# A change to a kernel

A Trainium2 kernel in Tile. Each change is traced through the code before it is run; then its result is given, and at the end why.

## The inputs

From the reference program:

~~~python
D_MODEL = 1024
BATCH = 1
SEQ = 4096
DEPTH = 1
CHUNK = 64
D_MIX = D_MODEL
D_POOL = D_MIX // 2
D_RWKV = D_MIX - D_POOL
POOL_WINDOWS = (2, 4, 8, 16)
N_POOL_GROUPS = len(POOL_WINDOWS)
POOL_GROUP = D_POOL // N_POOL_GROUPS
HEAD_SIZE = 64
N_RWKV_HEADS = D_RWKV // HEAD_SIZE
DECAY_LORA = 64
ICLR_LORA = 64
RWKV_SPLITS = (D_RWKV, DECAY_LORA, D_RWKV, D_RWKV, ICLR_LORA, D_RWKV)
D_RWKV_SEG = sum(RWKV_SPLITS)
N_IN = 2 * D_POOL + D_RWKV_SEG
NORM_EPS = 1e-6
GN_EPS = 64e-5
L2_EPS = 1e-12
kernel_name = "hybrid_pool_rwkv7_adaln_block"
_first_inputs = setup_inputs
_narrow_inputs = setup_inputs
~~~

The reference program's inputs, by name, type and shape:

~~~text
x: float32 [1, 4096, 1024]
c: float32 [1, 1024]
w_ada: float32 [1, 1024, 3072]
b_ada: float32 [1, 3072]
norm_g: float32 [1, 1024]
w_in: float32 [1, 1024, 3200]
pool_w: float32 [1, 4, 128, 128]
pool_scale: float32 [1, 512]
mu_shift: float32 [1, 2176]
w0: float32 [1, 512]
w_up: float32 [1, 64, 512]
a0: float32 [1, 512]
a_up: float32 [1, 64, 512]
k_k: float32 [1, 512]
k_a: float32 [1, 512]
r_k: float32 [1, 512]
ln_w: float32 [1, 512]
ln_b: float32 [1, 512]
w_out: float32 [1, 1024, 1024]
final_g: float32 [1024]
~~~

## The kernel

This version passes the check below.

~~~python
import itertools
import math
from contextlib import ExitStack
import concourse.bass as bass
import concourse.tile as tile
from concourse import mybir
from concourse.masks import make_identity
from concourse._compat import with_exitstack
F32 = mybir.dt.float32
F32R = mybir.dt.float32r
F16 = mybir.dt.float16
I32 = mybir.dt.int32
AF = mybir.ActivationFunctionType
ALU = mybir.AluOpType
AX = mybir.AxisListType
PSUM = bass.MemoryType.PSUM
DRAM = bass.MemoryType.DRAM
P = 128
D = 1024
KT = D // P
NPAIR = 4
NH = 8
HS = 64
C = 64
NM_POOL = 8
NM_RWKV = 17
HALO = 32
NORM_EPS = 1e-6
GN_EPS = 64e-5
L2_EPS = 1e-12
EXP_HALF = math.exp(-0.5)
WINDOWS = (2, 4, 8, 16)
V_BADA = 0
V_NG = 24
V_PS = 32
V_MU = 36
V_W0 = 53
V_A0 = 57
V_KK = 61
V_KA = 65
V_RK = 69
V_LNW = 73
V_LNB = 77
NV = 81
@with_exitstack
def kernel_body(
    ctx: ExitStack,
    tc: tile.TileContext,
    x: bass.AP,
    xT: bass.AP,
    c: bass.AP,
    w_ada: bass.AP,
    vecs: bass.AP,
    w_in: bass.AP,
    w_uT: bass.AP,
    pool_w: bass.AP,
    lora_up: bass.AP,
    w_out: bass.AP,
    final_g: bass.AP,
    out: bass.AP,
):
    nc = tc.nc
    T = x.shape[0]
    TB1 = 512
    NB1 = T // TB1
    TB2 = 256
    NB2 = T // TB2
    NCH = TB2 // C
    NI = NCH * NH
    FS, FE, FT, FQ, FA, FB, FY = 2, 2, 12, 4, 3, 2, 2
    FI = [4] * 16
    PF = 0.6
    PRI = 400
    V, A, G, PE, SP = nc.vector, nc.scalar, nc.gpsimd, nc.tensor, nc.sync
    cpool = ctx.enter_context(tc.tile_pool(name="cpool", bufs=1))
    dram = ctx.enter_context(tc.tile_pool(name="dram", bufs=1, space=DRAM))
    hT_hi = dram.tile([KT, P, HALO + T], F16, tag="hhi", name="hT_hi")
    hT_lo = dram.tile([KT, P, HALO + T], F16, tag="hlo", name="hT_lo")
    wo_d = [dram.tile([KT, P, D], F32, tag=f"wo{i}", name=f"wo_d{i}") for i in range(2)]
    mixp_d = [dram.tile([P, NPAIR, TB1], F32, tag=f"mp{i}", name=f"mixp{i}") for i in range(NB1)]
    mixr_d = [dram.tile([P, NPAIR, TB1], F32, tag=f"mr{i}", name=f"mixr{i}") for i in range(NB1)]
    ident = cpool.tile([P, P], F32, name="ident")
    make_identity(nc, ident)
    nhalf = cpool.tile([P, 16], F32, name="nhalf")
    G.memset(nhalf, -0.5)
    vec = cpool.tile([P, NV], F32, name="vec")
    SP.dma_start(vec, vecs)
    up = cpool.tile([P, 512], F32, name="up")
    SP.dma_start(up, lora_up)
    def pow2_scale(pool, psp, am, n, name):
        mx = pool.tile([P, 8], F32, tag="p2_mx", name=f"{name}_mx")
        for j0 in range(0, n, 4):
            m = min(4, n - j0)
            pt = psp.tile([P, 512], F32, tag="misc", name=f"{name}_t{j0}")
            for j in range(m):
                PE.transpose(pt[:, j * P : (j + 1) * P], am[:, j0 + j : j0 + j + 1].to_broadcast([P, P]), ident)
            V.tensor_reduce(mx[:, j0 : j0 + m], pt[:, : m * P].rearrange("p (j m) -> p j m", j=m), axis=AX.X, op=ALU.max)
        V.tensor_scalar_max(mx[:, :n], mx[:, :n], 1e-30)
        eb = pool.tile([P, 8], I32, tag="p2_eb", name=f"{name}_eb")
        V.tensor_scalar(eb[:, :n], mx[:, :n].bitcast(I32), 0x7F800000, None, op0=ALU.bitwise_and)
        si = cpool.tile([P, 2 * n], I32, tag=f"{name}_si", name=f"{name}_si")
        V.tensor_scalar(si[:, 0:n], eb[:, :n], -1.0, float(268 << 23), op0=ALU.mult, op1=ALU.add)
        V.tensor_scalar(si[:, n : 2 * n], eb[:, :n], 1.0, float(-(14 << 23)), op0=ALU.mult, op1=ALU.add)
        return si.bitcast(F32)
    def split_w(hi, lo, raw, s):
        A.activation(hi, raw, AF.Identity, bias=0.0, scale=s)
        V.scalar_tensor_tensor(lo, raw, s, hi, op0=ALU.mult, op1=ALU.subtract)
    w2stack = ExitStack()
    w2pool = w2stack.enter_context(tc.tile_pool(name="w2pool", bufs=1))
    w2_hi, w2_lo = {}, {}
    x0 = [w2pool.tile([P, TB1], F32, tag=f"w2{'hl'[k % 2]}{13 + k // 2}", name=f"x0_{k}") for k in range(KT)]
    c1 = cpool.tile([P, NM_RWKV], F32, name="c1")
    c2 = cpool.tile([P, NM_RWKV], F32, name="c2")
    with ExitStack() as ph:
        st = ph.enter_context(tc.tile_pool(name="st", bufs=8))
        w1pool = ph.enter_context(tc.tile_pool(name="w1pool", bufs=1))
        sm = ph.enter_context(tc.tile_pool(name="sm1", bufs=2))
        wk = ph.enter_context(tc.tile_pool(name="wk1", bufs=2))
        psm = ph.enter_context(tc.tile_pool(name="psm1", bufs=2, space=PSUM))
        psp = ph.enter_context(tc.tile_pool(name="psp1", bufs=5, space=PSUM))
        ones = w1pool.tile([P, P], F32, name="ones")
        G.memset(ones, 1.0)
        cb = w1pool.tile([P, D], F32, name="cb")
        crow = w1pool.tile([P, D], F32, tag="junk", name="crow")
        SP.dma_start(crow[0:1], c)
        for j in range(2):
            pt = psm.tile([P, 512], F32, tag="misc", name=f"cb{j}")
            PE.matmul(pt, ones[0:1, :], crow[0:1, j * 512 : j * 512 + 512], start=True, stop=True)
            A.copy(cb[:, j * 512 : j * 512 + 512], pt)
        mod = w1pool.tile([P, 24], F32, name="mod")
        order = list(range(8, 16)) + list(range(0, 8)) + list(range(16, 24))
        junk = w1pool.tile([P, D], F32, tag="junk", name="junk")
        def ada(j):
            wt = st.tile([P, D], F32, tag="st", name=f"wada{j}")
            SP.dma_start(wt, w_ada[j * P : (j + 1) * P, :])
            V.tensor_tensor_reduce(
                out=junk, in0=wt, in1=cb, scale=1.0, scalar=0.0,
                op0=ALU.mult, op1=ALU.add, accum_out=mod[:, j : j + 1],
            )
        w1_hi = [w1pool.tile([P, KT, P], F16, tag=f"w1h{m}", name=f"w1h{m}") for m in range(NM_POOL)]
        w1_lo = [w1pool.tile([P, KT, P], F16, tag=f"w1l{m}", name=f"w1l{m}") for m in range(NM_POOL)]
        ez = w1pool.tile([P, 4], F32, name="ez")
        eu = w1pool.tile([P, 4], F32, name="eu")
        def prep_group(raws, his, los, name):
            n = len(raws)
            am = sm.tile([P, 8], F32, tag="am", name=f"{name}_am")
            for j, r in enumerate(raws):
                V.tensor_reduce(am[:, j : j + 1], r, axis=AX.XY, op=ALU.max, apply_absolute_value=True)
            sc = pow2_scale(sm, psm, am, n, name)
            for j, r in enumerate(raws):
                split_w(his[j], los[j], r, sc[:, j : j + 1])
            return sc
        def load_x(b, j):
            xt = st.tile([P, D], F32, tag="st", name=f"xt{b}_{j}")
            SP.dma_start(xt, x[b * TB1 + j * P : b * TB1 + (j + 1) * P, :])
            return xt
        def row_scale(b, ss):
            V.tensor_scalar(ss, ss, 1.0 / D, NORM_EPS, op0=ALU.mult, op1=ALU.add)
            rs = sm.tile([P, 4], F32, tag="rs", name=f"rs{b}")
            G.tensor_tensor(rs, ss, nhalf[:, :4], op=ALU.pow)
            pr = psm.tile([P, 512], F32, tag="misc", name=f"pr{b}")
            for j in range(4):
                PE.transpose(pr[:, j * P : (j + 1) * P], rs[:, j : j + 1].to_broadcast([P, P]), ident)
            rb = wk.tile([P, 512], F32, tag="rb", name=f"rb{b}")
            A.copy(rb, pr)
            return rb
        def rms(b, xs):
            ss = sm.tile([P, 4], F32, tag="ss", name=f"ss{b}")
            for j in range(4):
                xt = xs[j]
                A.activation(xt, xt, AF.Square, accum_out=ss[:, j : j + 1])
            return row_scale(b, ss)
        def hidden(b, rb, k):
            t0 = b * TB1
            hi = wk.tile([P, 512], F16, tag="hi", name=f"hi{b}_{k}", bufs=11)
            lo = wk.tile([P, 512], F16, tag="lo", name=f"lo{b}_{k}", bufs=11)
            gk, sk = gs_s[:, k : k + 1], shift_s[:, k : k + 1]
            if b == 0:
                xk = x0[k]
                A.activation(hi, xk, AF.Identity, bias=sk, scale=gk)
                V.tensor_scalar(xk, xk, gk, sk, op0=ALU.mult, op1=ALU.add)
                V.tensor_sub(lo, xk, hi)
            else:
                xk = wk.tile([P, 512], F32, tag="xk", name=f"xk{b}_{k}", bufs=5)
                SP.dma_start(xk, xT[k * P : (k + 1) * P, t0 : t0 + TB1])
                V.scalar_tensor_tensor(xk, xk, gk, rb, op0=ALU.mult, op1=ALU.mult)
                A.activation(hi, xk, AF.Identity, bias=sk, scale=1.0)
                V.scalar_tensor_tensor(lo, xk, sk, hi, op0=ALU.add, op1=ALU.subtract)
            SP.dma_start(hT_hi[k, :, HALO + t0 : HALO + t0 + TB1], hi)
            SP.dma_start(hT_lo[k, :, HALO + t0 : HALO + t0 + TB1], lo)
            return hi, lo
        zr, ur, pm = {}, {}, []
        def load_z(q):
            zr[q] = []
            for g in (2 * q, 2 * q + 1):
                raw = st.tile([P, KT, P], F32, tag="st", name=f"wz{g}")
                SP.dma_start(raw, w_in[4 + g])
                zr[q].append(raw)
        def prep_z(q):
            a = 4 + 2 * q
            sc = prep_group(zr[q], w1_hi[a : a + 2], w1_lo[a : a + 2], f"scz{q}")
            V.tensor_scalar_mul(ez[:, 2 * q : 2 * q + 2], sc[:, 2:4], 0.5)
        def scale_z(q):
            V.tensor_scalar_mul(ez[:, 2 * q : 2 * q + 2], ez[:, 2 * q : 2 * q + 2], i_h)
        def load_u(q):
            ur[q] = []
            for g in (2 * q, 2 * q + 1):
                wu = st.tile([P, D], F32, tag="st", name=f"wuT{g}")
                SP.dma_start(wu, w_uT[g])
                ur[q].append(wu)
        def prep_u(q):
            raws = []
            for g in (2 * q, 2 * q + 1):
                wu = ur[q][g - 2 * q]
                raw = st.tile([P, KT, P], F32, tag="st", name=f"wu{g}")
                for k2 in range(2):
                    pt = psm.tile([P, 512], F32, tag="misc", name=f"wup{g}_{k2}")
                    for k in range(4):
                        kt = 4 * k2 + k
                        PE.matmul(pt[:, k * P : (k + 1) * P], wu[:, kt * P : (kt + 1) * P], pw[:, g, :], start=True, stop=True)
                    A.copy(raw[:, 4 * k2 : 4 * k2 + 4, :], pt.rearrange("p (k m) -> p k m", k=4))
                raws.append(raw)
            a = 2 * q
            sc = prep_group(raws, w1_hi[a : a + 2], w1_lo[a : a + 2], f"scu{q}")
            V.tensor_mul(eu[:, a : a + 2], sc[:, 2:4], vec[:, V_PS + a : V_PS + a + 2])
        def scale_u(q):
            e = eu[:, 2 * q : 2 * q + 2]
            V.tensor_scalar_mul(e, e, i_h)
            V.tensor_mul(e, e, ez[:, 2 * q : 2 * q + 2])
        def load_x0(k):
            SP.dma_start(x0[k], xT[k * P : (k + 1) * P, 0:TB1])
            sq = wk.tile([P, TB1], F32, tag="tz", name=f"sq{k}", bufs=4)
            A.activation(sq, x0[k], AF.Square)
            if k == 0:
                pm.append(psm.tile([P, TB1], F32, tag="misc", name="pm"))
            PE.matmul(pm[0], ones, sq, start=(k == 0), stop=(k == KT - 1))
        def rms0():
            sb = wk.tile([P, TB1], F32, tag="tz", name="sb", bufs=4)
            A.copy(sb, pm[0])
            pt = psm.tile([P, 512], F32, tag="misc", name="sbt")
            for j in range(4):
                PE.transpose(pt[:, j * P : (j + 1) * P], sb[:, j * P : (j + 1) * P], ident)
            ss = sm.tile([P, 4], F32, tag="ss", name="ss0")
            V.tensor_copy(ss, pt.rearrange("p (j m) -> p j m", j=4)[:, :, 0])
            rb = row_scale(0, ss)
            pm.append(rb)
        pw = w1pool.tile([P, 4, P], F32, name="pw")
        def load_pw():
            SP.dma_start(pw, pool_w)
        shift_s = w1pool.tile([P, KT], F32, name="shift_s")
        gs_s = w1pool.tile([P, KT], F32, name="gs_s")
        hb = w1pool.tile([P, 2], F32, name="hb")
        def gain():
            V.tensor_add(mod[:, 8:16], mod[:, 8:16], vec[:, V_BADA + 8 : V_BADA + 16])
            V.scalar_tensor_tensor(gs_s, mod[:, 8:16], 1.0, vec[:, V_NG : V_NG + 8], op0=ALU.add, op1=ALU.mult)
            V.tensor_reduce(hb[:, 0:1], gs_s, axis=AX.X, op=ALU.max, apply_absolute_value=True)
        steps = {"Z": load_z, "z": prep_z, "U": load_u, "u": prep_u, "y": scale_z, "v": scale_u}
        plan = (
            "a a x0 x1 Z0 x2 x3 a x4 x5 x6 x7 z0 a a a r a g0 g1 g2 g3 g4 a g5 g6 a g7 a a a "
            "a a a a M Z1 z1 y1 y0 p U0 u0 h0 h1 h2 h3 h4 h5 h6 h7 U1 v0 u1 v1 "
        )
        it = iter(order[:16])
        hs = []
        for tok in plan.split():
            op, q = tok[0], int(tok[1:] or 0)
            if op == "a":
                for j in itertools.islice(it, 1):
                    ada(j)
                    if j == 15:
                        gain()
            elif op == "x":
                load_x0(q)
            elif op == "r":
                rms0()
            elif op == "p":
                load_pw()
            elif op == "M":
                for j in it:
                    ada(j)
                V.tensor_add(mod[:, 0:8], mod[:, 0:8], vec[:, V_BADA : V_BADA + 8])
                V.tensor_reduce(hb[:, 1:2], mod[:, 0:8], axis=AX.X, op=ALU.max, apply_absolute_value=True)
                V.scalar_tensor_tensor(hb[:, 0:1], hb[:, 0:1], math.sqrt(D), hb[:, 1:2], op0=ALU.mult, op1=ALU.add)
                sch = pow2_scale(sm, psm, hb, 1, "sch")
                s_h, i_h = sch[:, 0:1], sch[:, 1:2]
                V.tensor_scalar_mul(gs_s, gs_s, s_h)
                V.tensor_scalar_mul(shift_s, mod[:, 0:8], s_h)
            elif op == "g":
                G.tensor_mul(x0[q], x0[q], pm[1])
            elif op == "h":
                hs.append(hidden(0, pm[1], q))
            else:
                steps[op](q)
        def prep_w2(g):
            ms = [0, 1, 2, 3, 4] if g == 0 else list(range(4 * g + 1, 4 * g + 5))
            rs = []
            for m in ms:
                raw = st.tile([P, KT, P], F32, tag="st", name=f"w2raw{m}")
                SP.dma_start(raw, w_in[NM_POOL + m])
                rs.append(raw)
                w2_hi[m] = w2pool.tile([P, KT, P], F16, tag=f"w2h{m}", name=f"w2h{m}")
                w2_lo[m] = w2pool.tile([P, KT, P], F16, tag=f"w2l{m}", name=f"w2l{m}")
            n = len(ms)
            sc = prep_group(rs, [w2_hi[m] for m in ms], [w2_lo[m] for m in ms], f"sc2_{g}")
            mu = vec[:, V_MU + ms[0] : V_MU + ms[0] + n]
            iw = sm.tile([P, 5], F32, tag="iw", name=f"iw{g}")
            V.tensor_scalar_mul(iw[:, :n], sc[:, n : 2 * n], i_h)
            V.tensor_mul(c2[:, ms[0] : ms[0] + n], iw[:, :n], mu)
            V.tensor_sub(c1[:, ms[0] : ms[0] + n], iw[:, :n], c2[:, ms[0] : ms[0] + n])
        gate = {}
        def prep_gate():
            for j in order[16:]:
                ada(j)
            V.tensor_add(mod[:, 16:24], mod[:, 16:24], vec[:, V_BADA + 16 : V_BADA + 24])
            grow = gate["row"] = w1pool.tile([P, D], F32, tag="junk", name="grow")
            for k2 in range(2):
                pt = psm.tile([P, 512], F32, tag="misc", name=f"gr{k2}")
                for j in range(4):
                    col = 16 + 4 * k2 + j
                    PE.transpose(pt[:, j * P : (j + 1) * P], mod[:, col : col + 1].to_broadcast([P, P]), ident)
                A.copy(grow[:, 512 * k2 : 512 * k2 + 512], pt)
        def prep_wo(k):
            wt = st.tile([P, D], F32, tag="st", name=f"wo{k}")
            SP.dma_start(wt, w_out[k])
            V.tensor_mul(wt, wt, gate["row"])
            hi = st.tile([P, D], F32R, tag="st", name=f"woh{k}")
            A.copy(hi, wt)
            SP.dma_start(wo_d[0][k], hi.bitcast(F32))
            lo = st.tile([P, D], F32R, tag="st", name=f"wol{k}")
            V.tensor_sub(lo, wt, hi.bitcast(F32))
            SP.dma_start(wo_d[1][k], lo.bitcast(F32))
        zh = w1pool.tile([P, KT, HALO], F16, name="zh")
        G.memset(zh, 0.0)
        SP.dma_start(hT_hi[:, :, 0:HALO].rearrange("k p t -> p k t"), zh)
        SP.dma_start(hT_lo[:, :, 0:HALO].rearrange("k p t -> p k t"), zh)
        rc = w1pool.tile([P, 16], F32, name="rc")
        for t in range(16):
            G.memset(rc[:, t : t + 1], 1.0 / (t + 1))
        rcg = w1pool.tile([P, 4, 16], F32, name="rcg")
        for g, win in enumerate(WINDOWS):
            V.tensor_scalar_max(rcg[:, g, :], rc, 1.0 / win)
        halo = w1pool.tile([P, 4, 16], F32, name="halo")
        G.memset(halo, 0.0)
        def proj(b, hs, ms):
            pps = [psp.tile([P, 512], F32, tag="pp", name=f"pp{b}_{m}") for m in ms]
            for k, (hi, lo) in enumerate(hs):
                for m, pp in zip(ms, pps):
                    PE.matmul(pp, w1_hi[m][:, k, :], hi, start=(k == 0), stop=False)
                    PE.matmul(pp, w1_hi[m][:, k, :], lo, start=False, stop=False)
                    PE.matmul(pp, w1_lo[m][:, k, :], hi, start=False, stop=(k == KT - 1))
            return pps
        def gated(b, g, pz):
            tz = wk.tile([P, 512], F32, tag="tz", name=f"tz{b}_{g}", bufs=4)
            A.activation(tz, pz, AF.Tanh, bias=0.0, scale=ez[:, g : g + 1])
            V.scalar_tensor_tensor(tz, tz, 1.0, pz, op0=ALU.add, op1=ALU.mult)
            return tz
        def pooled(b, g, pu, tz):
            win = WINDOWS[g]
            up = wk.tile([P, 528], F32, tag="up", name=f"up{b}_{g}")
            V.tensor_copy(up[:, 0:16], halo[:, g, :])
            A.activation(up[:, 16:528], pu, AF.Identity, bias=0.0, scale=eu[:, g : g + 1])
            V.tensor_copy(halo[:, g, :], up[:, 512:528])
            cur, sh = up, 1
            while sh < win:
                nlo = 16 - (win - 2 * sh) if 2 * sh < win else 16
                nx = wk.tile([P, 528], F32, tag=f"sum{sh % 3}", name=f"sum{b}_{g}_{sh}", bufs=1)
                V.tensor_add(nx[:, nlo:528], cur[:, nlo:528], cur[:, nlo - sh : 528 - sh])
                cur, sh = nx, 2 * sh
            df = wk.tile([P, 512], F32, tag="df", name=f"df{b}_{g}")
            V.scalar_tensor_tensor(df, cur[:, 16:528], 1.0 / win, up[:, 16:528], op0=ALU.mult, op1=ALU.subtract)
            if b == 0:
                V.tensor_mul(df[:, 0:16], cur[:, 16:32], rcg[:, g, :])
                V.tensor_sub(df[:, 0:16], df[:, 0:16], up[:, 16:32])
            V.tensor_mul(df, df, tz)
            SP.dma_start(mixp_d[b][:, g, :], df)
        def side(b):
            todo = [(lambda q=q: prep_w2(q)) for q in range(4)] + [prep_gate]
            todo += [(lambda k=k: (prep_wo(k), prep_wo(k + 1), prep_wo(k + 2), prep_wo(k + 3))) for k in (0, 4)]
            for f in todo[max(b - 1, 0) : b] if b < NB1 - 1 else todo[max(b - 1, 0) :]:
                f()
        NA = 3
        for b in range(NB1):
            if b == 0:
                tzs = []
                for q in range(2):
                    pz = proj(b, hs, (4 + 2 * q, 5 + 2 * q))
                    tzs += [gated(b, 2 * q + i, pz[i]) for i in range(2)]
                (pu,) = proj(b, hs, (0,))
                pooled(b, 0, pu, tzs[0])
            else:
                pz, pu = proj(b, hs, (4, 0))
                pooled(b, 0, pu, gated(b, 0, pz))
            side(b)
            for g in range(1, 4):
                if b == 0:
                    tz = tzs[g]
                else:
                    (pz,) = proj(b, hs, (4 + g,))
                    tz = gated(b, g, pz)
                if g == 2 and b + 1 < NB1:
                    rb = rms(b + 1, [load_x(b + 1, j) for j in range(4)])
                if g == 3 and b + 1 < NB1:
                    nh = [hidden(b + 1, rb, k) for k in range(NA)]
                (pu,) = proj(b, hs, (g,))
                pooled(b, g, pu, tz)
            if b + 1 < NB1:
                hs = nh + [hidden(b + 1, rb, k) for k in range(NA, KT)]
    with ExitStack() as ph:
        k2c = ph.enter_context(tc.tile_pool(name="k2c", bufs=1))
        hp = ph.enter_context(tc.tile_pool(name="hp", bufs=3))
        wk = ph.enter_context(tc.tile_pool(name="wk2", bufs=1))
        sm = ph.enter_context(tc.tile_pool(name="sm2", bufs=2))
        blk = ph.enter_context(tc.tile_pool(name="blk", bufs=1))
        ps_pj = ph.enter_context(tc.tile_pool(name="ps_pj", bufs=3, space=PSUM))
        ps_sc = ph.enter_context(tc.tile_pool(name="ps_sc", bufs=2, space=PSUM))
        ps_x = ph.enter_context(tc.tile_pool(name="ps_x", bufs=2, space=PSUM))
        ps_s = ph.enter_context(tc.tile_pool(name="ps_s", bufs=1, space=PSUM))
        bones = k2c.tile([P, P], F32, name="bones")
        cmat = k2c.tile([P, P], F32, name="cmat")
        G.memset(bones, 0.0)
        G.memset(bones[0:64, 0:64], 1.0)
        G.memset(bones[64:128, 64:128], 1.0)
        V.scalar_tensor_tensor(cmat, bones, -1.0 / HS, ident, op0=ALU.mult, op1=ALU.add)
        hsel = k2c.tile([P, 32], F32, name="hsel")
        G.memset(hsel, 0.0)
        G.memset(hsel[0:64, 0:1], 1.0)
        G.memset(hsel[64:128, 1:2], 1.0)
        ssb = k2c.tile([P, TB2], F32, name="ssb")
        mask = k2c.tile([P, P], F32, name="mask")
        G.memset(mask, 1.0)
        for pb in range(2):
            for fb in range(2):
                mv = mask[64 * pb : 64 * pb + 64, 64 * fb : 64 * fb + 64]
                G.affine_select(
                    out=mv, in_=mv, pattern=[[1, 64]],
                    compare_op=ALU.is_gt if fb == 0 else ALU.is_ge,
                    fill=0.0, base=0, channel_multiplier=-1,
                )
        rst = k2c.tile([P, TB2], F32, name="rst")
        G.memset(rst, 1.0)
        for j in range(NCH):
            G.memset(rst[:, j * C : j * C + 1], 0.0)
        pv = k2c.tile([P, 9, 4], F32, name="pv")
        HW0, HA0, NKK, HKA, OKA, HRK, HLW, HLB = range(8)
        for dst, src, mul, add in (
            (HW0, V_W0, 0.5, 0.0), (HA0, V_A0, 0.5, 0.0), (NKK, V_KK, -0.5, 0.0),
            (HKA, V_KA, 0.5, 0.0), (OKA, V_KA, -0.5, 1.0), (HRK, V_RK, 0.5, 0.0),
            (HLW, V_LNW, 0.5, 0.0), (HLB, V_LNB, 0.5, 0.0),
        ):
            V.tensor_scalar(pv[:, dst, :], vec[:, src : src + 4], mul, add, op0=ALU.mult, op1=ALU.add)
        NPT = 2
        Ppad = [k2c.tile([P, NCH, C + 1], F32, name=f"Ppad{j}") for j in range(NPT)]
        for t_ in Ppad:
            G.memset(t_[:, :, 0:1], 1.0)
        one = k2c.tile([P, 1], F32, name="one")
        G.memset(one, 1.0)
        S = k2c.tile([P, NPAIR, HS], F32, name="S")
        G.memset(S, 0.0)
        cexp = -EXP_HALF * 0.5
        def front(b, f):
            t0 = b * TB2
            a0_, a1_ = HALO - 1 + t0, HALO + t0 + TB2
            hh, hl = [], []
            for q in range(2):
                for hx, tag, src in ((hh, "hh", hT_hi), (hl, "hl", hT_lo)):
                    ht = hp.tile([P, 4, TB2 + 1], F16, tag=tag, name=f"{tag}{b}_{q}")
                    SP.dma_start(ht, src[4 * q : 4 * q + 4, :, a0_:a1_].rearrange("k p t -> p k t"))
                    hx += [ht[:, k, :] for k in range(4)]
            def seg(m, name, bufs=2):
                pp = ps_pj.tile([P, TB2 + 1], F32, tag="pj", name=f"pj{b}_{m}")
                for k in range(KT):
                    if k:
                        yield
                    unpin(PE.matmul(pp, w2_hi[m][:, k, :], hh[k], start=(k == 0), stop=False))
                    PE.matmul(pp, w2_hi[m][:, k, :], hl[k], start=False, stop=False)
                    PE.matmul(pp, w2_lo[m][:, k, :], hh[k], start=False, stop=(k == KT - 1))
                sg = wk.tile([P, TB2], F32, tag=name, name=f"{name}{b}_{m}", bufs=bufs)
                A.activation(sg, pp[:, 1:], AF.Identity, bias=0.0, scale=c1[:, m : m + 1])
                V.scalar_tensor_tensor(sg, pp[:, :TB2], c2[:, m : m + 1], sg, op0=ALU.mult, op1=ALU.add)
                return sg
            AR = blk.tile([P, NPAIR, NCH, 2, C], F32, tag="AR", name=f"AR{b}", bufs=2)
            bon = blk.tile([P, NPAIR, TB2], F32, tag="bon", name=f"bon{b}", bufs=2)
            szt = blk.tile([P, NPAIR, TB2], F32, tag="szt", name=f"szt{b}", bufs=2)
            pc = blk.tile([P, NPAIR, NCH], F32, tag="pc", name=f"pc{b}", bufs=2)
            UV = blk.tile([P, NCH, 512], F32, tag="UV", name=f"UV{b}", bufs=2)
            f.update(AR=AR, bon=bon, szt=szt, pc=pc, UV=UV)
            lo = yield from seg(0, "lo", bufs=1)
            A.activation(lo[0:64], lo[0:64], AF.Tanh)
            yield
            c3 = lambda t_: t_.rearrange("q (c t) -> q c t", c=NCH)
            todo = []
            sqs = []
            for p in range(NPAIR):
                kS = yield from seg(1 + 4 * p, "kS")
                sq = wk.tile([P, TB2], F32, tag=f"sq{p}", name=f"sq{b}_{p}")
                sqs.append(sq)
                A.activation(sq, kS, AF.Square, scale=vec[:, V_KK + p : V_KK + p + 1])
                yield
                rS = yield from seg(2 + 4 * p, "rS")
                ps_ = slice(p * P, (p + 1) * P)
                pl, pa = (ps_pj.tile([P, TB2], F32, tag="pj", name=f"{n}{b}_{p}") for n in ("pl", "pa"))
                PE.matmul(pl, up[0:64, ps_], lo[0:64], start=True, stop=True)
                PE.matmul(pa, up[64:128, ps_], lo[64:128], start=True, stop=True)
                tw = wk.tile([P, TB2], F32, tag="tw", name=f"tw{b}_{p}")
                A.activation(tw, pl, AF.Tanh, bias=pv[:, HW0, p : p + 1], scale=0.5)
                ta = wk.tile([P, TB2], F32, tag="ta", name=f"ta{b}_{p}")
                A.activation(ta, pa, AF.Tanh, bias=pv[:, HA0, p : p + 1], scale=0.5)
                A.activation(tw, tw, AF.Identity, bias=one, scale=1.0)
                L = wk.tile([P, TB2], F32, tag="L", name=f"L{b}_{p}")
                V.tensor_tensor_scan(L, rst, tw, 0.0, op0=ALU.mult, op1=ALU.add)
                Pp = Ppad[p % NPT]
                A.activation(Pp[:, :, 1:], c3(L), AF.Exp, bias=0.0, scale=cexp)
                Pi = wk.tile([P, TB2], F32, tag="Pi", name=f"Pi{b}_{p}")
                A.activation(Pi, L, AF.Exp, bias=0.0, scale=-cexp)
                if todo:
                    todo.pop(0)()
                yield
                vS = yield from seg(3 + 4 * p, "vS")
                if p == 0:
                    BK = f["BK"] = blk.tile([P, NPAIR, NCH, 2, C], F32, tag="BK", name=f"BK{b}")
                tb = wk.tile([P, TB2], F32, tag="L", name=f"tb{b}_{p}")
                V.scalar_tensor_tensor(tb, ta, 1.0, kS, op0=ALU.add, op1=ALU.mult)
                A.activation(ta, ta, AF.Identity, bias=pv[:, OKA, p : p + 1], scale=pv[:, HKA, p : p + 1])
                V.scalar_tensor_tensor(AR[:, p, :, 0, :], c3(kS), vec[:, V_KK + p : V_KK + p + 1], Pp[:, :, 0:C], op0=ALU.mult, op1=ALU.mult)
                V.scalar_tensor_tensor(BK[:, p, :, 0, :], c3(tb), pv[:, NKK, p : p + 1], c3(Pi), op0=ALU.mult, op1=ALU.mult)
                V.tensor_mul(ta, ta, kS)
                V.tensor_mul(AR[:, p, :, 1, :], c3(rS), Pp[:, :, 1:])
                V.tensor_mul(BK[:, p, :, 1, :], c3(ta), c3(Pi))
                G.tensor_copy(pc[:, p, :], Pp[:, :, C])
                if todo:
                    todo.pop(0)()
                rk = wk.tile([P, TB2], F32, tag="rk", name=f"rk{b}_{p}")
                V.scalar_tensor_tensor(rk, rS, pv[:, HRK, p : p + 1], ta, op0=ALU.mult, op1=ALU.mult)
                yield
                zS = yield from seg(4 + 4 * p, "zS")
                tz = wk.tile([P, TB2], F32, tag="L", name=f"tz{b}_{p}")
                A.activation(tz, zS, AF.Tanh, bias=0.0, scale=0.5)
                V.scalar_tensor_tensor(szt[:, p, :], tz, 1.0, zS, op0=ALU.add, op1=ALU.mult)
                def cent(p=p, vS=vS):
                    vps = ps_pj.tile([P, 4, P], F32, tag="pj", name=f"vps{b}_{p}")
                    for j in range(2):
                        PE.matmul(vps[:, j, :], vS[:, j * P : (j + 1) * P], cmat, start=True, stop=True)
                    if p == NPAIR - 1:
                        for q in range(NPAIR):
                            PE.matmul(vps[32 * q : 32 * q + 32, 2:4, :], hsel, sqs[q].rearrange("q (j t) -> q j t", j=2), start=True, stop=True)
                        A.copy(ssb.rearrange("q (j t) -> q j t", j=2), vps[:, 2:4, :])
                    for j in range(2):
                        A.copy(
                            UV[64:128].rearrange("q (c j) e -> q c j e", j=2)[:, :, j, p * P : (p + 1) * P],
                            vps[64 * j : 64 * j + 64, 0:2],
                        )
                def late(p=p, rk=rk, vS=vS):
                    pb = ps_pj.tile([P, TB2], F32, tag="pj", name=f"pb{b}_{p}")
                    PE.matmul(pb, bones, rk, start=True, stop=True)
                    V.tensor_mul(bon[:, p, :], pb, vS)
                todo = [cent, late]
                if p < NPAIR - 1:
                    yield
            f["todo"] = todo
            yield
        def scores(b, f, fill):
            AR, BK = f["AR"], f["BK"]
            d2 = sm.tile([64, NI], F32, tag="d2", name=f"d2_{b}")
            d2T = sm.tile([P, 32], F32, tag="d2T", name=f"d2T{b}")
            sc = blk.tile([P, NI, P], F32, tag="sc", name=f"sc{b}")
            BT = blk.tile([P, NCH, 512], F32, tag="BT", name=f"BT{b}")
            for ch in range(NCH):
                pts = [pool.tile([P, 512], F32, tag=tg, name=f"scp{b}_{ch}_{tg}") for pool, tg in ((ps_sc, "sc"), (ps_x, "px"))]
                for j in range(4):
                    for hq in range(2):
                        o = 64 * hq
                        PE.matmul(
                            pts[hq][:, j * P : (j + 1) * P],
                            BK[o : o + 64, j, ch].rearrange("q a t -> q (a t)"),
                            AR[o : o + 64, j, ch].rearrange("q a t -> q (a t)"),
                            start=True, stop=True,
                        )
                for hq in range(2):
                    V.tensor_mul(
                        sc[:, ch * NH : (ch + 1) * NH, :].rearrange("q (j h) t -> q j h t", h=2)[:, :, hq],
                        pts[hq].rearrange("q (j t) -> q j t", j=4),
                        mask.unsqueeze(1).to_broadcast([P, 4, P]),
                    )
                fill(FS + 1)
                if ch == 2:
                    pt = ps_sc.tile([P, 512], F32, tag="sc", name=f"d2p{b}")
                    for c_ in range(NCH):
                        PE.transpose(pt[:64, c_ * P : (c_ + 1) * P], ssb[:, c_ * C : (c_ + 1) * C], ident)
                    V.tensor_scalar_max(
                        d2.rearrange("q (c p h) -> q c p h", c=NCH, h=2),
                        pt[:64].rearrange("q (c p e) -> q c p e", c=NCH, e=32)[:, :, :, 0:2], L2_EPS * L2_EPS,
                    )
                    V.reciprocal(d2, d2)
                    for g in range(2):
                        V.transpose(d2T[64 * g : 64 * g + 64], d2)
                if ch in (0, 3):
                    f["todo"].pop(0)()
                fill(FS)
                if ch % 2 == 0:
                    run(gns[0], 1)
            f["sc"], f["BT"], f["d2T"] = sc, BT, d2T
        def inverse(b, f, fill):
            fi = iter(FI)
            sc, d2T = f["sc"], f["d2T"]
            MT = f["UV"][0:64].rearrange("q c (h t) -> q (c h) t", h=NH)
            Ab = blk.tile([P, 32, 32], F32, tag="Ab", name=f"Ab{b}")
            W = blk.tile([P, 16, 32], F32, tag="W", name=f"W{b}")
            with tc.high_priority(offset=PRI):
                for kb in range(2):
                    o = 32 * kb
                    V.transpose(Ab[o : o + 32], sc[o : o + 32, :, o : o + 32].rearrange("s i t -> s t i"))
                V.tensor_mul(Ab[0:64], Ab[0:64], d2T[0:64].unsqueeze(2).to_broadcast([64, 32, 32]))
                A.copy(Ab[64:128], Ab[0:64])
                for g in range(2):
                    V.tensor_copy(W[64 * g : 64 * g + 64], Ab[0:64].rearrange("q (t g) s -> q t g s", g=2)[:, :, g, :])
            fill(next(fi))
            BK, BT = f["BK"], f["BT"]
            for ch in range(NCH):
                pt = ps_sc.tile([P, 512], F32, tag="sc", name=f"btp{b}_{ch}")
                for p in range(NPAIR):
                    PE.transpose(pt[:, p * P : (p + 1) * P], BK[:, p, ch].rearrange("q a t -> q (a t)"), ident)
                A.copy(BT[:, ch, :], pt)
                fill(FE)
            for k in range(30, 0, -1):
                r0 = (k + 1) // 2
                n = 16 - r0
                tmp = blk.tile([P, 16, 32], F32, tag="Wt", name=f"Wt{b}_{k}")
                with tc.high_priority(offset=PRI):
                    V.tensor_mul(
                        tmp[:, :n, :k],
                        W[:, r0:, k : k + 1].to_broadcast([P, n, k]),
                        Ab[:, k : k + 1, :k].to_broadcast([P, n, k]),
                    )
                    V.tensor_add(W[:, r0:, :k], W[:, r0:, :k], tmp[:, :n, :k])
                if k % 2 == 0:
                    fill(next(fi))
            Wf = W.rearrange("q t c -> q (t c)")
            MQ = blk.tile([P, NI, 32], F32, tag="Ab", name=f"MQ{b}")
            with tc.high_priority(offset=PRI):
                for kb in range(2):
                    for g in range(2):
                        q0 = 64 * g + 32 * kb
                        o = Wf[q0 : q0 + 32, g : g + 1]
                        G.memset(bass.AP(tensor=o.tensor, offset=o.offset, ap=[list(o.ap)[0], [34, 16]]), 1.0)
                V.tensor_mul(W, W, d2T.unsqueeze(1).to_broadcast([P, 16, 32]))
                for g in range(2):
                    V.transpose(MT[:, :, 0:32].rearrange("c i (t g) -> c g t i", g=2)[:, g], W[64 * g : 64 * g + 64])
                V.transpose(MQ[0:32], MT[0:32, :, 0:32])
                A.copy(MT[32:64, :, 32:64], MT[32:64, :, 0:32])
                G.memset(MT[32:64, :, 0:32], 0.0)
            fill(FT)
            f["px"] = [ps_x.tile([P, 512], F32, tag="px", name=f"px{b}_{hf}") for hf in range(2)]
            run(lead(b, f, 0))
            pt = ps_sc.tile([P, 512], F32, tag="sc", name=f"qp{b}")
            for j in range(8):
                for q in range(4):
                    i = 8 * q + j
                    PE.matmul(pt[32 * q : 32 * q + 32, j * 32 : (j + 1) * 32], sc[0:32, i, 32:64], MQ[0:32, i, :], start=True, stop=True)
            for q in range(4):
                A.copy(MQ[32:64, 8 * q : 8 * q + 8, :], pt[32 * q : 32 * q + 32, 0:256].rearrange("t (i c) -> t i c", c=32))
            fill(FQ)
            pt = ps_sc.tile([P, 512], F32, tag="sc", name=f"m21p{b}")
            for j in range(8):
                for q in range(4):
                    i = 8 * q + j
                    PE.matmul(pt[32 * q : 32 * q + 32, j * 32 : (j + 1) * 32], MQ[32:64, i, :], MT[32:64, i, 32:64], start=True, stop=True)
            for q in range(4):
                A.copy(MT[0:32, 8 * q : 8 * q + 8, 32:64], pt[32 * q : 32 * q + 32, 0:256].rearrange("c (i t) -> c i t", t=32))
        pin = [False]
        def ordered(mm):
            pin[0] = True
            return tc.keep_in_program_order(mm)
        def unpin(mm):
            if pin[0]:
                tc.keep_in_program_order(mm)
                pin[0] = False
        def lead(b, f, ch):
            UV, sc, (pe, po) = f["UV"], f["sc"], f["px"]
            par = 256 * (ch % 2)
            for p in range(NPAIR):
                for hf, px in ((0, pe), (1, po)):
                    h, o = 2 * p + hf, 64 * hf
                    ordered(PE.matmul(
                        px[o : o + 64, par + p * HS : par + (p + 1) * HS], sc[64:128, ch * NH + h, 0:64],
                        UV[64:128, ch, h * HS : (h + 1) * HS], start=(p == 0), stop=False, skip_group_check=True,
                    ))
                yield
        def chain(b, f, fill):
            AR, UV, sc, BT, pc = f["AR"], f["UV"], f["sc"], f["BT"], f["pc"]
            MT = UV[0:64].rearrange("q c (h t) -> q (c h) t", h=NH)
            pe, po = f["px"]
            uo = 4 * HS
            for ch in range(NCH):
                par = 256 * (ch % 2)
                psn = ps_s.tile([P, 512], F32, tag="psn", name=f"psn{b}_{ch}")
                if ch % 2 == 0:
                    y = blk.tile([P, 512], F32, tag="y", name=f"y{b}_{ch}", bufs=3)
                yv = y[64 * (ch % 2) : 64 * (ch % 2) + 64].rearrange("q (j f e) -> q j f e", f=2, e=HS)
                uv = UV[0:64, ch, :].rearrange("q (j f e) -> q j f e", f=2, e=HS)
                for p in range(NPAIR):
                    cs = slice(par + p * HS, par + (p + 1) * HS)
                    for ar in range(2):
                        for hf, px in ((0, pe), (1, po)):
                            o, ro = 64 * hf, 64 * (hf ^ ar)
                            ordered(PE.matmul(
                                px[ro : ro + 64, cs], AR[o : o + 64, p, ch, ar, :], S[o : o + 64, p, :],
                                start=(p == 0 and ar == 1), stop=(ar == 0), skip_group_check=True,
                            ))
                xa = blk.tile([64, 2, 256], F32, tag="W", name=f"xa{b}_{ch}")
                for hf, px in ((0, pe), (1, po)):
                    with tc.high_priority(offset=PRI):
                        A.copy(xa[:, hf, :], px[64 * hf : 64 * hf + 64, par : par + 256])
                fill(FA)
                nl = lead(b, f, ch + 1) if ch + 1 < NCH else iter(())
                for p in range(NPAIR):
                    for hf in range(2):
                        ordered(PE.matmul(
                            psn[64 * hf : 64 * hf + 64, uo + p * HS : uo + (p + 1) * HS],
                            MT[:, ch * NH + 2 * p + hf, :], xa[:, hf, p * HS : (p + 1) * HS],
                            start=True, stop=True, skip_group_check=True,
                        ))
                    run(nl, 1)
                for hf in range(2):
                    with tc.high_priority(offset=PRI):
                        A.copy(uv[:, :, hf], psn[64 * hf : 64 * hf + 64, uo:].rearrange("q (j e) -> q j e", e=HS))
                run(gns[0], 1)
                Sd = blk.tile([P, NPAIR, HS], F32, tag="Wt", name=f"Sd{b}_{ch}")
                V.tensor_mul(Sd, S, pc[:, :, ch : ch + 1].to_broadcast([P, NPAIR, HS]))
                fill(FB)
                for h in range(NH):
                    o, e = 64 * (h % 2), slice(h * HS, (h + 1) * HS)
                    ordered(PE.matmul(
                        psn[o : o + 64, (h // 2) * HS : (h // 2 + 1) * HS], BT[:, ch, e], UV[:, ch, e],
                        start=True, stop=True, skip_group_check=True,
                    ))
                with tc.high_priority(offset=PRI):
                    for p in range(NPAIR):
                        V.scalar_tensor_tensor(
                            S[:, p, :], psn[:, p * HS : (p + 1) * HS], pc[:, p, ch : ch + 1], Sd[:, p, :], op0=ALU.mult, op1=ALU.add,
                        )
                for h in range(NH):
                    hf, o = h % 2, 64 * (1 - h % 2)
                    ordered(PE.matmul(
                        (pe, po)[hf][o : o + 64, par + (h // 2) * HS : par + (h // 2 + 1) * HS],
                        sc[:, ch * NH + h, 64:128], UV[:, ch, h * HS : (h + 1) * HS],
                        start=False, stop=True, skip_group_check=True,
                    ))
                for hf, px in ((0, pe), (1, po)):
                    o = 64 * (1 - hf)
                    A.copy(yv[:, :, hf], px[o : o + 64, par : par + 256].rearrange("q (j e) -> q j e", e=HS))
                run(gns[0])
                if ch % 2 == 1:
                    gns[0] = gn(b, f, ch // 2, y)
                    run(gns[0], 1)
                fill(FY)
        def gn(b, f, j, y):
            bon, szt = f["bon"], f["szt"]
            ysq = blk.tile([P, 512], F32, tag="y", name=f"ysq{b}_{j}", bufs=3)
            A.activation(ysq, y, AF.Square)
            var = sm.tile([P, NH], F32, tag="var", name=f"var{b}_{j}")
            V.tensor_reduce(var, ysq.rearrange("q (h j) -> q h j", h=NH), axis=AX.X, op=ALU.add)
            V.tensor_scalar(var, var, 1.0 / HS, GN_EPS, op0=ALU.mult, op1=ALU.add)
            rstd = sm.tile([P, NH], F32, tag="rstd", name=f"rstd{b}_{j}")
            G.tensor_tensor(rstd, var, nhalf[:, :NH], op=ALU.pow)
            yield
            V.tensor_mul(
                y.rearrange("q (h j) -> q h j", h=NH), y.rearrange("q (h j) -> q h j", h=NH),
                rstd.unsqueeze(2).to_broadcast([P, NH, HS]),
            )
            yield
            gn_out(b, f, j, y)
        def gn_out(b, f, j, y):
            bon, szt = f["bon"], f["szt"]
            pt = ps_sc.tile([P, 512], F32, tag="sc", name=f"ytp{b}_{j}")
            mx = blk.tile([P, NPAIR, P], F32, tag="y", name=f"mx{b}_{j}", bufs=3)
            for p in range(NPAIR):
                PE.transpose(pt[:, p * P : (p + 1) * P], y[:, p * P : (p + 1) * P], ident)
            for p in range(NPAIR):
                A.activation(mx[:, p, :], pt[:, p * P : (p + 1) * P], AF.Identity, bias=pv[:, HLB, p : p + 1], scale=pv[:, HLW, p : p + 1])
            V.tensor_add(mx, mx, bon[:, :, j * P : (j + 1) * P])
            V.tensor_mul(mx, mx, szt[:, :, j * P : (j + 1) * P])
            t0 = b * TB2 + j * P
            SP.dma_start(mixr_d[t0 // TB1][:, :, t0 % TB1 : t0 % TB1 + P], mx)
        wo = [[[None, None] for _ in range(KT)] for _ in range(2)] + [[]]
        def load_wo():
            i = 0
            for k in range(KT):
                for part in range(2):
                    for n in range(2):
                        tg = f"w2{'hl'[i % 2]}{i // 2}"
                        wt = w2pool.tile([P, 512], F32R, tag=tg, name=f"wo{part}_{k}_{n}")
                        SP.dma_start(wt.bitcast(F32), wo_d[part][k, :, 512 * n : 512 * n + 512])
                        wo[part][k][n] = wt
                        i += 1
            for n in range(2):
                fg = w2pool.tile([P, 512], F32, tag=f"w2{'hl'[n]}{NM_RWKV - 1}", name=f"fg{n}")
                SP.dma_start(fg, final_g[:, 512 * n : 512 * n + 512].to_broadcast([P, 512]))
                wo[2].append(fg)
        def run(g, n=100000):
            for _ in range(n):
                if next(g, run) is run:
                    return
        def project(b):
            bd, o = b * TB2 // TB1, b * TB2 % TB1
            if b % 2 == 0:
                mh = blk.tile([P, KT, TB2], F32R, tag="AR", name=f"mh{b}", bufs=2)
                ml = blk.tile([P, KT, TB2], F32R, tag="UV", name=f"ml{b}", bufs=2)
            else:
                mh = blk.tile([P, KT, TB2], F32R, tag="BK", name=f"mh{b}")
                ml = [wk.tile([P, TB2], F32R, tag=n, name=f"ml{b}_{n}{i}", bufs=2) for i in range(2) for n in ("kS", "rS", "vS", "zS")]
            for q, src in enumerate((mixp_d, mixr_d)):
                ks = slice(4 * q, 4 * q + 4)
                mk = blk.tile([P, 4, TB2], F32, tag=("bon", "szt")[q], name=f"mk{b}_{q}", bufs=2)
                SP.dma_start(mk, src[bd][:, :, o : o + TB2])
                A.copy(mh[:, ks, :], mk)
                if b % 2 == 0:
                    V.tensor_sub(ml[:, ks, :], mk, mh[:, ks, :].bitcast(F32))
                else:
                    for k in range(4 * q, 4 * q + 4):
                        V.tensor_sub(ml[k], mk[:, k - 4 * q], mh[:, k, :].bitcast(F32))
            for j in range(TB2 // P):
                t0 = b * TB2 + j * P
                xt = [hp.tile([P, 512], F32, tag=("hh", "hl")[n], name=f"x3_{b}_{j}_{n}") for n in range(2)]
                ss = sm.tile([P, 2], F32, tag="ss3", name=f"ss3_{b}_{j}")
                ts_ = slice(j * P, (j + 1) * P)
                for n in range(2):
                    ns = slice(512 * n, 512 * n + 512)
                    SP.dma_start(xt[n], x[t0 : t0 + P, ns])
                    po = ps_pj.tile([P, 512], F32, tag="pj", name=f"po{b}_{j}_{n}")
                    for k in range(KT):
                        unpin(PE.matmul(po, mh[:, k, ts_], wo[0][k][n], start=(k == 0), stop=False))
                        PE.matmul(po, mh[:, k, ts_], wo[1][k][n], start=False, stop=False)
                        PE.matmul(po, (ml[:, k] if b % 2 == 0 else ml[k])[:, ts_], wo[0][k][n], start=False, stop=(k == KT - 1))
                        yield
                    V.tensor_add(xt[n], po, xt[n])
                    sq = blk.tile([P, 512], F32, tag="Ab", name=f"sq3_{b}_{j}_{n}")
                    A.activation(sq, xt[n], AF.Square, accum_out=ss[:, n : n + 1])
                rs = sm.tile([P, 1], F32, tag="rs3", name=f"rs3_{b}_{j}")
                V.tensor_add(rs, ss[:, 0:1], ss[:, 1:2])
                V.tensor_scalar(rs, rs, 1.0 / D, NORM_EPS, op0=ALU.mult, op1=ALU.add)
                G.tensor_tensor(rs, rs, nhalf[:, :1], op=ALU.pow)
                for n in range(2):
                    V.scalar_tensor_tensor(xt[n], xt[n], rs, wo[2][n], op0=ALU.mult, op1=ALU.mult)
                    SP.dma_start(out[t0 : t0 + P, 512 * n : 512 * n + 512], xt[n])
        gns = [iter(())]
        fs = {0: {}}
        run(front(0, fs[0]))
        for b in range(NB2):
            f = fs[b]
            nf = fs[b + 1] = {}
            gf = front(b + 1, nf) if b + 1 < NB2 else iter(())
            fill = lambda n, gf=gf: run(gf, n)
            scores(b, f, fill)
            if b == NB2 - 1:
                gp = itertools.chain(*(project(q) for q in range(NB2)))
                fill = lambda n: run(gp, math.ceil(n * PF))
            inverse(b, f, fill)
            chain(b, f, fill)
            run(gf)
            if b + 2 == NB2 or NB2 == 1:
                load_wo()
        run(gns[0])
        run(gp)
    w2stack.close()
_INS = ["x", "xT", "c", "w_ada", "vecs", "w_in", "w_uT", "pool_w", "lora_up", "w_out", "final_g"]
def _layout(inputs):
    import numpy as np
    g = {k: np.asarray(v) for k, v in inputs.items()}
    x = np.ascontiguousarray(g["x"][0])
    cols = lambda a: np.reshape(a, (-1, P)).T
    w = g["w_in"][0]
    mu = g["mu_shift"][0]
    dp = 512
    base = 2 * dp
    r0, wl0, k0, v0, al0, z0 = 0, 512, 576, 1088, 1600, 1664
    lora_cols = np.concatenate([np.arange(wl0, wl0 + 64), np.arange(al0, al0 + 64)])
    order = [lora_cols]
    for p in range(NPAIR):
        for o in (k0, r0, v0, z0):
            order.append(np.arange(o + p * P, o + (p + 1) * P))
    tiles = [np.arange(m * P, (m + 1) * P) for m in range(NM_POOL)] + [base + o for o in order]
    w_t = np.stack([w[:, t].reshape(KT, P, P).transpose(1, 0, 2) for t in tiles])
    vecs = np.concatenate(
        [cols(g["b_ada"][0]), cols(g["norm_g"][0]), cols(g["pool_scale"][0])]
        + [mu[o][:, None] for o in order]
        + [cols(g[n][0]) for n in ("w0", "a0", "k_k", "k_a", "r_k", "ln_w", "ln_b")],
        axis=1,
    )
    return {
        "x": x,
        "xT": x.T,
        "c": g["c"],
        "w_ada": g["w_ada"][0].T,
        "vecs": vecs,
        "w_in": w_t,
        "w_uT": w[:, :dp].T.reshape(4, P, D),
        "pool_w": g["pool_w"][0].transpose(1, 0, 2),
        "lora_up": np.concatenate([g["w_up"][0], g["a_up"][0]], axis=0),
        "w_out": g["w_out"][0].reshape(KT, P, D),
        "final_g": g["final_g"].reshape(1, D),
    }
def kernel(**inputs):
    import numpy as _np
    import concourse.bacc as _bacc
    import concourse.tile as _tile
    from concourse import mybir as _mybir
    from concourse.bass_utils import run_bass_kernel_spmd as _run
    laid = _layout(inputs)
    T = laid["x"].shape[0]
    nc = _bacc.Bacc("TRN2", target_bir_lowering=False, num_devices=1)
    arrays, args = {}, []
    for name in _INS:
        a = _np.ascontiguousarray(laid[name])
        arrays[f"in_{name}_dram"] = a
        args.append(nc.dram_tensor(f"in_{name}_dram", a.shape, _mybir.dt.from_np(a.dtype), kind="ExternalInput").ap())
    args.append(nc.dram_tensor("out_0_dram", (T, D), F32, kind="ExternalOutput").ap())
    with _tile.TileContext(nc) as tc:
        kernel_body(tc, *args)
    r = _run(nc, [arrays], core_ids=[0])
    return r.results[0]["out_0_dram"].reshape(1, T, D)
~~~

## The check

Each version is built for the chip and then run in the instruction-level simulator with its race detector on. The run must end, and the outputs must be finite and agree with the reference within bounds. A version can fail by a data race, a semaphore race, a deadlock, NaN or inf, wrong values, a read of memory that it has not written, or a refusal by the build. The simulator fills memory that was never written with NaN and refuses most reads of bytes that still belong to an earlier tile. Tile gives a tile its slot at its first write; tiles of one tag take their slots in the order in which the code first writes them, while other ready work may be reordered; a deadlock over slots is found when the kernel is built. The race detector takes semaphore waits and drains, with what follows from them, as order. Queue order serves between TensorE's matmuls and transposes, except in the row-tile case below; on another engine it does not order a compute instruction's write after an earlier compute instruction's read, whatever the distance. It also counts as data races, when nothing orders them, two engines on one PSUM bank and 32-partition quadrant, reads included; two matmuls from different row tiles of one tiling mode into one bank and quadrant; and two Pool instructions in which different Q7 cores both read or both write the same 16 partitions, the cores being counted from each operand's start partition. A wait on an engine's compute instruction covers its earlier compute instructions. Most reads of SBUF or PSUM bytes last written under another tensor's name are refused, padding included.

## Change 1, to the kernel above

~~~diff
--- before.py
+++ after.py
@@ -783,9 +783,9 @@
         wo = [[[None, None] for _ in range(KT)] for _ in range(2)] + [[]]
         def load_wo():
             i = 0
-            for k in range(KT):
-                for part in range(2):
-                    for n in range(2):
+            for n in range(2):
+                for k in range(KT):
+                    for part in range(2):
                         tg = f"w2{'hl'[i % 2]}{i // 2}"
                         wt = w2pool.tile([P, 512], F32R, tag=tg, name=f"wo{part}_{k}_{n}")
                         SP.dma_start(wt.bitcast(F32), wo_d[part][k, :, 512 * n : 512 * n + 512])
@@ -849,10 +849,11 @@
             nf = fs[b + 1] = {}
             gf = front(b + 1, nf) if b + 1 < NB2 else iter(())
             fill = lambda n, gf=gf: run(gf, n)
-            scores(b, f, fill)
             if b == NB2 - 1:
                 gp = itertools.chain(*(project(q) for q in range(NB2)))
                 fill = lambda n: run(gp, math.ceil(n * PF))
+                run(gns[0])
+            scores(b, f, fill)
             inverse(b, f, fill)
             chain(b, f, fill)
             run(gf)
~~~

### Trace

1. The hunks.
- Hunk 1: `load_wo` loops n outermost, which changes the w2pool tag holding each `wo[part][k][n]`.
- Hunk 2: for b = 15, `gp`, the new `fill` and `run(gns[0])` now precede `scores`. `project` is traced inside `scores(15)`. It touches tags AR, UV, BK, bon, szt, Ab, hh/hl, pj, kS/rS/vS/zS, ss3 and rs3.

2. Hunk 1. i still runs 0..31 over tags w2h0..w2l15, each 2048 bytes per partition; fg takes w2h16 and w2l16. `wo[part][k][n]` loads columns `512 * n` onward of `wo_d[part][k]` as before. `load_wo` is traced after `run(gf)` at b = 14, so every read of w2_hi/w2_lo by front(15) precedes it. Values and slots both hold.

3. `run(gns[0])` at b = 15. It finishes gn(14, j=1), begun at ch 3 of chain(14): the rstd multiply, then `gn_out`. That reads bon14 and szt14 and writes mixr_d[7]. It uses "sc" and "y" slots whose earlier users are already traced. Later calls on the exhausted generator return at once. All accessors of bon14 and szt14 are now traced before `project(0)`.

4. The SBUF slots taken by `project(0)`, with b even.
- mh0 (AR, bufs 2): AR14's last read is in chain(14), so the slot frees; AR15 stays live.
- ml0 (UV, bufs 2): UV14 is freed the same way.
- mk0_0 and mk0_1 take the bon14 and szt14 slots, freed by step 3. bon15 is live.
- xt takes hh/hl (bufs 3), which front(15) has finished reading.
- mixp_d[0] and mixr_d[0] were written long before.

5. Progress of `gp` in scores(15). `fill(3)` gives ceil(1.8) = 2 steps and `fill(2)` gives ceil(1.2) = 2 steps, so each ch takes 4.
- ch 0: steps 1-2, then cent(p=3), then steps 3-4.
- ch 1: steps 5-8.
- ch 2: step 9 resumes after k = 7, traces `V.tensor_add(xt[n], po, xt[n])` and the Square into sq3_0_0_0 (tag Ab), and opens po0_0_1 with k = 0. Steps 10-12 follow.
- ch 3: steps 13-14, then late, then steps 15-16.
Only half of project(0)'s 32 steps are used.

6. pj slots, 3 bufs. po0_0_0 opens at step 1, and vps15_3 takes a second slot and is released by its `A.copy` calls. po0_0_1 opens at step 9, and pb15_3 takes a slot at ch 3. Tiles left from front(15) have all their readers traced. At most two are held open, so no cycle forms. Each tile has its own bank, so the po groups keep their written-bits while cent and late run.

7. Do wk tiles still needed by the todo get overwritten? cent reads vS(p=3) and sqs; late reads rk and vS. Only odd `project` blocks use the kS/rS/vS/zS tags, and project(1) starts at step 33, after both have run. That reuse comes too late to harm them.

8. The Ab tag has one slot, and this needs the step count through inverse(15).
- sq3_0_0_0 is written at step 9 and has no later reader. Ab14 and MQ14 are finished, so it takes the slot and frees it.
- inverse opens with `V.transpose(Ab[o : o + 32], ...)`, the first write of Ab15.
- `fill(next(fi))` = ceil(2.4) = 3 runs steps 17-19.
- Step 17 ends po0_0_1 and traces `A.activation(sq, xt[n], AF.Square, accum_out=ss[:, n : n + 1])` into sq3_0_0_1, tag Ab.
- Ab15 is still read later, in the k loop, by `Ab[:, k : k + 1, :k]`. The Square must therefore wait until k = 1 is done.

9. Is that wait new? In the passing code `gp` starts in inverse: 3 steps, then 2 per `fill(FE)`. Step 9 falls at btp ch 2, also while Ab15 is live. The wait itself is old, so the question is what the k loop needs. It uses W, Ab and Wt, all on V, and W comes from `A.copy(Ab[64:128], ...)` and V copies traced before step 17. It needs nothing behind the Square. Tile may reorder ready work, so the blocked Square is placed later.

10. BK, one slot. Steps 17-19 plus fills of 2 after btp ch 0..3 reach step 27, and mh1 (tag BK) comes at step 33, in the second k-loop fill (28-30, 31-33). All BK15 reads, in scores and the btp transposes, are traced by then.

11. How far does the stalled project chain extend? The k loop has 15 fills of 3, reaching step 72, against step 56 before. project(2) starts at step 65.
- mh2 takes mh0's AR slot and ml2 takes ml0's UV slot; AR15 and UV15 hold the others.
- mk tiles rotate through one free slot each.
- po, xt and ss stall behind the Squares, and none of them feeds the k loop.
- MQ15 (tag Ab) now queues behind Squares from steps 17, 25, 33, 41, 49, 57 and 65. They need earlier project work (xt slots freed by earlier out DMAs, and pj slots) and the reads of Ab15 and BK15, which are traced before MQ15. No dependency on MQ15 or chain(15) appears.

12. End of chain(15). FT 8, FQ 3 and four times (2+2+2) add 35 steps, ending near step 107 in project(3). mixr_d[7] is read only by project(14) and project(15), after the final `run(gns[0])`. In tag Ab, Squares traced after MQ15 wait for its readers in inverse.

13. Weighing. No fault followed from the steps. The riskiest access is mk0 taking the bon14/szt14 slots inside scores, closed by the added `run(gns[0])`. The remaining risk is a slot deadlock from the longer Ab queue, where no cycle was found. The version is expected to pass.

Verdict before the run: it passes the check (chance of passing: 80 in 100).

### Result

The version passed the check. It also gave the right result on a Trainium2 chip.

## Why change 1 passed

A near version deadlocked:

~~~text
DeadlockException: Deadlock detected!
Tile mk0_1_22541 (needed by I-22542, InstDMACopy from kernel.py::813) is waiting for a slot of tag 'szt' of pool 'blk' (bufs=2); all of that tag's slots are held by szt14_20057, szt15_21267.
Tile mk0_0_22537 (needed by I-22538, InstDMACopy from kernel.py::813) is waiting for a slot of tag 'bon' of pool 'blk' (bufs=2); all of that tag's slots are held by bon14_20056, bon15_21266.
Tile x3_1_1_0_22924 (needed by I-22927, InstDMACopy from kernel.py::827) is waiting for a slot of tag 'hh' of pool 'hp' (bufs=3); all of that tag's slots are held by x3_0_0_0_22545, x3_0_1_0_22694, x3_1_0_0_22819.
[cut]
~~~

From that version to this one:

~~~diff
--- before.py
+++ after.py
@@ -853,4 +853,5 @@
                 gp = itertools.chain(*(project(q) for q in range(NB2)))
                 fill = lambda n: run(gp, math.ceil(n * PF))
+                run(gns[0])
             scores(b, f, fill)
             inverse(b, f, fill)
~~~

The weak place is `project(0)`, now begun at the first `fill` of `scores(15)`. Its mk0_0 and mk0_1 need a 'bon' and a 'szt' slot (bufs=2), held by the tiles of blocks 14 and 15. `gn_out` is the last reader of bon14 and szt14. The added `run(gns[0])` traces it before any project work, so both releases depend on nothing in `project`.

Without that line, `gn_out` is traced only at the end of ch 2, by `run(gns[0], 1)`. The message names the bon and szt waits; the cut text hides the rest of the cycle, which is likely this:
- mk0_0 waits for bon14, read by `V.tensor_add(mx, mx, bon[...])`.
- mx needs ytp, which follows d2p in tag "sc".
- d2p reads `ssb`, which cent copies from vps.
- vps follows po0_0_0 in tag "pj".
- po0_0_0 needs mh0, copied from mk0_0.

The 'hh' wait of x3_1_1_0 is downstream: the three holders wait for their po.

The deciding rule is the check's, not the Trainium skill's: tiles of one tag are first written in code order. In the original kernel `gp` first ran in `inverse`, after that ch 2 call. Hunk 1 only permutes 32 tags of 2048 bytes. The chip run also gave the right result.

The trace in hindsight. Steps 3 and 4 decided it: `run(gns[0])` frees bon14 and szt14 before mk0, the wait the near version's message names. The trace did not work out the cycle through tags "pj" and "sc"; step 6 counted pj slots but not the order of vps behind po0_0_0.

Step 9 is false in "W comes from `A.copy(Ab[64:128], ...)`": W is written by `V.tensor_copy` from `Ab[0:64]`; the `A.copy` feeds the Ab reads of the k loop. The conclusion stands. Step 1 is too wide in saying that hunk 1 changes the tag of each `wo[part][k][n]`: `wo[0][0][0]` (i = 0) and `wo[1][7][1]` (i = 31) keep theirs, and nothing rests on it.

The counts 16, 27, 72, 56, 35 and 107 recount correctly. The pass settles step 13's doubt about the Ab queue. No step rested on left-out lines.

To carry over. When interleaved work is started earlier and borrows a tag whose slots are all held, find the last reader of the tile it displaces. Check that this reader does not sit, for example through data, a slot wait, `tc.keep_in_program_order` or the first-write order of any shared tag, behind the new work; here it was enough to trace it first.
